# A change to a kernel

A Trainium2 kernel in Tile. Each change is traced through the code before it is run; then its result is given, and at the end why.

## The inputs

From the reference program:

~~~python
D_MODEL = 1024
BATCH = 1
SEQ = 1024
DEPTH = 1
CHUNK = 64
Q_BLOCK = 128
POOL_WINDOWS = (2, 4, 8, 16)
N_POOL_GROUPS = len(POOL_WINDOWS)
POOL_GROUP_DIM = D_MODEL // 8
POOL_DIM = N_POOL_GROUPS * POOL_GROUP_DIM
N_HEADS = 8
HEAD_DIM = D_MODEL // 16
V_HEAD_DIM = 2 * HEAD_DIM
QK_DIM = N_HEADS * 2 * HEAD_DIM
V_DIM = N_HEADS * V_HEAD_DIM
IN_DIM = POOL_DIM + 2 * QK_DIM + V_DIM
D_FF = 4 * D_MODEL
N_BRANCHES = 2
EPS = 1e-6
kernel_name = "hybrid_pool_diffattn_gated_encoder"
_drawn_inputs = setup_inputs
def setup_inputs(seed: int = 0) -> dict:
    key = jax.random.key(seed)
    ks = jax.random.split(key, 20)
    f32 = jnp.float32
    def nrm(k, shape, fan_in):
        return jax.random.normal(k, shape, f32) * (fan_in ** -0.5)
    def gain(k, shape):
        return 1.0 + 0.05 * jax.random.normal(k, shape, f32)
    return {
        "x": jax.random.normal(ks[0], (BATCH, SEQ, D_MODEL), f32),
        "g_mix": gain(ks[1], (DEPTH, D_MODEL)),
        "w_in": nrm(ks[2], (DEPTH, D_MODEL, IN_DIM), D_MODEL),
        "w_pool_grp": nrm(ks[3], (DEPTH, N_POOL_GROUPS, POOL_GROUP_DIM, POOL_GROUP_DIM), POOL_GROUP_DIM),
        "pool_scale": gain(ks[4], (DEPTH, POOL_DIM)),
        "g_q": gain(ks[5], (DEPTH, HEAD_DIM)),
        "g_k": gain(ks[6], (DEPTH, HEAD_DIM)),
        "lambda_qk": 0.1 * jax.random.normal(ks[7], (DEPTH, 4, HEAD_DIM), f32),
        "g_sub": gain(ks[8], (DEPTH, V_HEAD_DIM)),
        "w_branch_pool": nrm(ks[9], (DEPTH, POOL_DIM, D_MODEL), POOL_DIM),
        "w_branch_attn": nrm(ks[10], (DEPTH, V_DIM, D_MODEL), V_DIM),
        "w_gate": nrm(ks[11], (DEPTH, D_MODEL, N_BRANCHES * D_MODEL), D_MODEL),
        "b_gate": 0.01 * jax.random.normal(ks[12], (DEPTH, N_BRANCHES * D_MODEL), f32),
        "w_out": nrm(ks[13], (DEPTH, D_MODEL, D_MODEL), D_MODEL),
        "g_ffn": gain(ks[14], (DEPTH, D_MODEL)),
        "w_up": nrm(ks[15], (DEPTH, D_MODEL, D_FF), D_MODEL),
        "w_down": nrm(ks[16], (DEPTH, D_FF, D_MODEL), D_FF),
    }
def setup_inputs(seed=0):
    import zlib
    import numpy as np
    out = dict(_drawn_inputs(seed))
    spreads = {}
    factors = {'pool_scale': 2.671, 'g_q': 2.828, 'g_k': 2.782, 'g_sub': 2.739, 'b_gate': 8.0}
    for name, (base, spread) in spreads.items():
        noise = np.random.default_rng([zlib.crc32(name.encode()), seed]).standard_normal(out[name].shape)
        drawn = base * np.exp(spread * noise) if base else spread * noise
        out[name] = __import__('jax').numpy.asarray(drawn.astype(out[name].dtype))
    for name, factor in factors.items():
        out[name] = (out[name] * factor).astype(out[name].dtype)
    return out
~~~

## The kernel

This version passes the check below. Parts that the changes do not touch are left out, as marked.

~~~python
from contextlib import ExitStack, contextmanager
import concourse.bass as bass
import concourse.tile as tile
from concourse import mybir
from concourse.masks import make_identity
from concourse._compat import with_exitstack
F32 = mybir.dt.float32
F32R = mybir.dt.float32r
I32 = mybir.dt.int32
AF = mybir.ActivationFunctionType
ALU = mybir.AluOpType
AX = mybir.AxisListType
PSUM = bass.MemoryType.PSUM
DRAM = bass.MemoryType.DRAM
P = 128
S = 1024
D = 1024
NT = S // P
NK = D // P
H = 8
HD = 64
POOLD = 512
WINDOWS = (2, 4, 8, 16)
EPS = 1e-6
MASKED = 1.0e30
BIG = 3.0e38
LAMBDA_INIT = 0.2
N_U, N_W, N_RAW, N_V = 10, 8, 2, 6
N_FW, N_FR, N_GO, N_FO = 4, 4, 3, 2
N_Q, N_QN = 2, 2
N_Z, N_F, N_S, N_T = 2, 1, 2, 2
N_YU = 5
N_QKVW = 8 * H
N_AHEAD_B, N_AHEAD_A = 5, 3
PREP_AT = (10,14,18,22)
START = "x0 g w0 w1 w2u w3u x1 n0 c s0p s1 x2 s2p s3 x3 p"
NX = [-2, -1, 0, 0, 0, 1, 2, 3]
LX = [-2, -2, -2, -2, 0, 0, 1, 1]
FU = 170
N_SC = 8
N_GP = 1
FIRST_ACT = (
# ... lines 43 to 45 left out
FIRST_DVE = (
# ... lines 47 to 49 left out
FIRST_PE = "z00 tr10"
G_DIST, G_COLS = 1, 2
ON_DVE = "5674"
PACE, FILL = (2, 66), 48
N_OWN = 48
O = "B1 C2 H6 D3 R7 E4 F5 W-2 A0"
ORDER = [(w[0], int(w[1:])) for w in O.split()]
G_FIRST = 3
LATE = 700
# ... lines 59 to 81 left out
):
# ... lines 83 to 87 left out
    const = ctx.enter_context(tc.tile_pool(name="const", bufs=1))
    units = ctx.enter_context(tc.tile_pool(name="units", bufs=1))
    dram = ctx.enter_context(tc.tile_pool(name="dram", bufs=1, space=DRAM))
    mix = ctx.enter_context(ExitStack())
    hp0 = [mix.enter_context(tc.tile_pool(name=f"hp0{i}", bufs=4)) for i in "ab"]
    hp1 = [mix.enter_context(tc.tile_pool(name=f"hp1{i}", bufs=4)) for i in "ab"]
    rpool = mix.enter_context(tc.tile_pool(name="rpool", bufs=N_RAW))
    fp = mix.enter_context(tc.tile_pool(name="fp", bufs=1))
    hd = mix.enter_context(ExitStack())
    wpools = [hd.enter_context(tc.tile_pool(name="wq", bufs=N_W))]
    fos = hd.enter_context(ExitStack())
    fop = fos.enter_context(tc.tile_pool(name="fop", bufs=N_FO))
    attn = mix.enter_context(ExitStack())
    up = attn.enter_context(tc.tile_pool(name="up", bufs=N_U, side="right"))
    ph = attn.enter_context(ExitStack())
    sq_pool = ph.enter_context(tc.tile_pool(name="sq", bufs=1, side="right"))
    sp = ph.enter_context(tc.tile_pool(name="sp", bufs=1, side="right"))
    fqs = attn.enter_context(ExitStack())
    fq = fqs.enter_context(tc.tile_pool(name="fq", bufs=1, side="right"))
    ps_z = mix.enter_context(tc.tile_pool(name="ps_z", bufs=N_Z, space=PSUM))
    ps_f = mix.enter_context(tc.tile_pool(name="ps_f", bufs=N_F, space=PSUM))
    hcount = [0, 0]
    def htile(shape, dt, name, th):
        hcount[th] += 1
        return (hp1 if th else hp0)[(hcount[th] - 1) // 4 % 2].tile(shape, dt, tag="H", name=name)
    def ut(shape, dt, name):
        return up.tile(shape, dt, tag="U", name=name)
    def raw(shape, name):
        return rpool.tile(shape, F32, tag="raw", name=name)
    def f(ap):
        return ap.bitcast(F32)
    marks = {}
    def split(hi, lo, src, lo_eng=None, key=None):
        a = nc.scalar.copy(hi, src)
        b = (lo_eng or nc.vector).tensor_tensor(lo, src, f(hi), op=ALU.subtract)
        if key:
            marks[key + "h"], marks[key + "l"] = a.ins, b.ins
        return b
    def queue_behind(ins, first):
        tc.add_manual_dep(
            ins, first.name,
            mybir.DependencyInfo(mybir.DependencyClass.NoSync, mybir.DependencyReason.DATA),
            reason="issue order",
        )
    def in_turn(keys):
        keys = keys.split()
        for a, b in zip(keys, keys[1:]):
            queue_behind(marks[b], marks[a])
    def mm3(ps, lhs_hi, lhs_lo, rhs_hi, rhs_lo, first, last, more=False):
        kw = {"skip_group_check": True} if more else {}
        nc.tensor.matmul(ps, lhs_hi, rhs_hi, start=first, stop=False, **kw)
        nc.tensor.matmul(ps, lhs_hi, rhs_lo, start=False, stop=False, **kw)
        return nc.tensor.matmul(ps, lhs_lo, rhs_hi, start=False, stop=last, **kw).ins
    def wt(shape, name):
        return wpools[-1].tile(shape, F32R, tag="W", name=name)
    def fw_tile(shape, name):
        return fp.tile(shape, F32R, tag="fw", name=name, bufs=N_FW)
    def fo_tile(name):
        return fop.tile([P, 576], F32, tag="fo", name=name)
    def go_tile(name):
        return fp.tile([P, 512], F32, tag="go", name=name, bufs=N_GO)
    def fr_tile(shape, name):
        return fp.tile(shape, F32, tag="fr", name=name, bufs=N_FR)
    def fu_tile(name):
        return fq.tile([P, S], F32, tag="fu", name=name)
    def load_cols2(src, c0, name, tile_fn):
        rw = raw([P, 4, 2 * P], f"r{name}")
        nc.sync.dma_start(rw, src[0 : 4 * P, c0 : c0 + 2 * P].rearrange("(kk p) c -> p kk c", p=P))
        ws = []
        for j in range(2):
            w = tile_fn([P, 2, 4, P], f"w{name}_{j}")
            split(w[:, 0], w[:, 1], rw[:, :, j * P : (j + 1) * P], nc.gpsimd)
            ws.append([w])
        return ws
    def load_rows(src, r0, c0, name, tile_fn):
        rw = raw([P, 2, 512], f"r{name}")
        nc.sync.dma_start(rw, src[r0 : r0 + 2 * P, c0 : c0 + 512].rearrange("(kk p) c -> p kk c", p=P))
        ws = []
        for j in range(2):
            w = tile_fn([P, 2, 512], f"w{name}_{j}")
            split(w[:, 0], w[:, 1], rw[:, j, :])
            ws.append(w)
        return ws
    def proj_T(ps, ws, rhs, th, nk=NK):
        for k in range(nk):
            w = ws[k // 4]
            r_hi, r_lo = rhs(k, th)
            mm3(ps, w[:, 0, k % 4, :], w[:, 1, k % 4, :], r_hi, r_lo, k == 0, k == nk - 1)
        return ps
    def split_halves(rw, name, tile_fn):
        ts = []
        for th in range(2):
            t = tile_fn([P, 2, 512], F32R, f"{name}_{th}", th)
            split(t[:, 0, :], t[:, 1, :], rw[:, th * 512 : (th + 1) * 512])
            ts.append(t)
        return ts
    def load_split(src, r0, name, tile_fn):
        rw = raw([P, S], f"r{name}")
        loaded[name] = nc.sync.dma_start(rw, src[r0 : r0 + P, :]).ins
        return split_halves(rw, name, tile_fn)
    def y_scaled(d, rbs):
        rw = wpools[-1].tile([P, S], F32, tag="W", name=f"ry{d}")
        nc.sync.dma_start(rw, y_dram[d * P : (d + 1) * P, :])
        n = S // len(rbs)
        for i, rb in enumerate(rbs):
            js = slice(i * n, (i + 1) * n)
            nc.sync.dma_start(rb, r_dram[d][js].partition_broadcast(P))
            nc.vector.scalar_tensor_tensor(rw[:, js], rw[:, js], gs, rb, op0=ALU.mult, op1=ALU.mult)
        return rw
    def pair(t):
        return t[:, 0, :], t[:, 1, :]
    def branch_pool(d, ws, ps_fn):
        gs_ = [gate_half(d, th) for th in range(2)]
        for th in range(2):
            ps = proj_T(ps_fn(f"bp{d}_{th}"), ws, lambda k, th: pair(ypT[k][th]), th, nk=4)
            nc.vector.tensor_tensor(mp[d, th], ps, gs_[th], op=ALU.mult)
    identf = units.tile([P, P], F32, name="identf")
    make_identity(nc, identf)
    mhalf = const.tile([P, NT], F32, name="mhalf")
    nc.gpsimd.memset(mhalf, -0.5)
    ones = units.tile([P, P], F32R, name="ones")
    nc.gpsimd.memset(f(ones), 1.0)
    inv = const.tile([P, 16], F32, name="inv")
    for i in range(16):
        nc.gpsimd.memset(inv[:, i : i + 1], 1.0 / (i + 1))
    cols = const.tile([P, 24], F32, name="cols")
    gs = const.tile([P, 1], F32, name="gs")
    zero = const.tile([P, 1], F32, name="zero")
    y_dram = dram.tile([D, S], F32, name="y_dram")
    r_dram = dram.tile([H, S], F32, name="r_dram")
    p_dram = dram.tile([POOLD, S], F32, name="p_dram")
    g_dram = dram.tile([NK, P, 4, 512], F32, name="g_dram")
    s_dram = dram.tile([NK, 3, P, 4, P], F32, name="s_dram")
    yd = dram.tile([S, D], F32, name="yd")
    def rsq(dst, ss, n, c):
        first = nc.vector.tensor_scalar(dst, ss, c, EPS, op0=ALU.mult, op1=ALU.add).ins
        nc.gpsimd.tensor_tensor(dst, dst, mhalf[:, :n], op=ALU.pow)
        return first
    def norm_transpose(xt, gb, t, dst, hn, small, banks, halves=False):
        th, c0 = t // 4, (t % 4) * P
        ss = small.tile([P, 1], F32, tag="ss", name=f"ss{t}", bufs=2)
        rs = small.tile([P, 1], F32, tag="rs", name=f"rs{t}", bufs=2)
        if halves:
            s1 = small.tile([P, 1], F32, tag="ss1", name=f"ss1{t}")
# ... lines 232 to 241 left out
        for j in range(2):
# ... lines 243 to 247 left out
            ps = trp.tile([P, 512], F32, tag=trtag, name=f"hps{t}_{j}")
# ... lines 249 to 253 left out
            for i in range(2):
                kp = 2 * j + i
                src = ps[:, i * 256 : (i + 1) * 256].rearrange("p (a b) -> p a b", a=2)
                split(
                    dst[kp, th, 0][:, :, c0 : c0 + P], dst[kp, th, 1][:, :, c0 : c0 + P], src, key=f"T{t}{kp}"
                )
    def alloc_T(tile_fn, prefix, th):
        return {
            (kp, th, hl): tile_fn([P, 2, 512], F32R, f"{prefix}{kp}_{th}_{hl}", th)
            for kp in range(NK // 2)
            for hl in range(2)
        }
    with ExitStack() as pps:
        ps_s = pps.enter_context(tc.tile_pool(name="ps_s", bufs=N_S, space=PSUM))
        ps_o = pps.enter_context(tc.tile_pool(name="ps_o", bufs=1, space=PSUM))
        ps_t = pps.enter_context(tc.tile_pool(name="ps_t", bufs=N_T, space=PSUM))
        def s1(shape, dt, name, tag, bufs=1):
            return sq_pool.tile(shape, dt, tag=tag, name=name, bufs=bufs)
        xs, x_loads = {}, []
        def utf(shape, name):
            return ut(shape, F32, name)
        def kv_tiles(h):
            K = [ut([P, 2, 512], F32R, f"K{h}_{i}") for i in range(2)]
            V = [ut([P, 4, 2, P], F32R, f"V{h}_{i}") for i in range(2)]
            KV[h] = (K, V)
        def load_x(t):
            xs[t] = ut([P, D], F32, f"x{t}")
            for c in range(0, D, 512 if t == 0 else D):
                e = c + 512 if t == 0 else D
                x_loads.append(nc.sync.dma_start(xs[t][:, c:e], x[t * P : (t + 1) * P, c:e]).ins)
# ... lines 284 to 286 left out
        def load_w(h, kp, raw_fn=raw):
            rw = raw_fn([P, 2, 384], f"rqkv{h}_{kp}")
            for i in range(2):
                marks[f"lw{h}{2 * kp + i}"] = nc.sync.dma_start(
                    rw[:, i, :].rearrange("p (s c) -> p s c", s=3),
                    w_qkv[:, 2 * kp + i, :, h * P : (h + 1) * P],
                ).ins
            raws[h, kp] = rw
        def norm_x(t):
            if t % 4 == 0:
                hT.update(alloc_T(htile, "hT", t // 4))
            if FU >> t & 1:
                hn = fu_tile(f"hn{t}")
            else:
                hn = ut([P, D], F32, f"hn{t}")
            banks = [(ps_t, "tr"), (ps_s, "sc")][: 2 if t < N_SC else 1]
            gb = g_ps if t < N_GP else [gmb[:, 0:512], gmb[:, 512:D]]
            norm_transpose(xs.pop(t), gb, t, hT, hn, sp, banks, t == 0)
        def split_w(h, kp, eng):
            rw = raws.pop((h, kp))
            for i in range(2):
                w = wt([P, 2, 384], f"wqkv{h}_{2 * kp + i}")
                split(w[:, 0, :], w[:, 1, :], rw[:, i, :], eng, "" if h else f"w{2 * kp + i}")
                Wh.setdefault(h, []).append(w)
        KV = {}
        hT = {}
        for w in START.split():
# ... lines 314 to 324 left out
            elif w[0] == "p":
                gqk = sp.tile([P, 2, HD], F32, name="gqk")
# ... lines 327 to 333 left out
            elif w[0] == "g":
# ... lines 335 to 338 left out
                g_ps = [pool.tile([P, 512], F32, tag=tag, name=f"g_ps{tag}") for pool, tag in banks]
                for j, ps in enumerate(g_ps):
                    nc.tensor.matmul(ps, f(ones)[0:1, :], g_row[0:1, j * 512 : (j + 1) * 512], start=True, stop=True)
        rows = sp.tile([32, P], F32, name="rows")
# ... lines 343 to 348 left out
        def distances():
            di = ut([P, S], I32, "di")
            nc.gpsimd.iota(di, pattern=[[-1, S]], base=S - P, channel_multiplier=1)
            nc.scalar.activation(dist, di, AF.Abs)
            nc.gpsimd.memset(dist[0:64, S - 64 : S], MASKED)
        def columns():
            cols_ps = ps_t.tile([P, 512], F32, tag="tr", name="cols_ps")
            nc.tensor.transpose(cols_ps[:, 0:32], rows, identf[0:32, 0:32])
            nc.vector.tensor_copy(cols, cols_ps[:, 0:24])
            nc.vector.tensor_scalar(gs, cols[:, 20:21], 1.0 - LAMBDA_INIT, None, op0=ALU.mult)
        def small_params():
            marks["gg"] = nc.vector.scalar_tensor_tensor(
                gg, gqk[:, 0, :], HD ** -0.5, gqk[:, 1, :], op0=ALU.mult, op1=ALU.mult
            ).ins
            marks["lp"] = nc.vector.tensor_tensor(lp, lqk[:, 0:4:2, :], lqk[:, 1:4:2, :], op=ALU.mult).ins
            marks["ls"] = nc.vector.tensor_reduce(ls, lp, axis=AX.X, op=ALU.add).ins
            marks["lx"] = nc.scalar.activation(ls, ls, AF.Exp).ins
            marks["nl"] = nc.vector.scalar_tensor_tensor(
                nlam, ls[:, 1:2], -LAMBDA_INIT, ls[:, 0:1], op0=ALU.add, op1=ALU.subtract
            ).ins
        sq = sp.tile([P, 4, HD + 1], F32, name="sq")
        nc.gpsimd.memset(sq[:, :, HD : HD + 1], EPS)
        gg = sp.tile([P, HD], F32, name="gg")
        lp = sp.tile([P, 2, HD], F32, name="lp")
        ls = sp.tile([P, 2], F32, name="ls")
        nlam = sp.tile([P, 1], F32, name="nlam")
# ... lines 375 to 377 left out
        SS = {}
        gghs = {}
        def head_start(h):
            gghs[h] = sp.tile([P, HD], F32, tag="ggh", name=f"ggh{h}", bufs=2)
            nc.gpsimd.tensor_scalar(gghs[h], gg, -(2.0 ** (h + 1)), None, op0=ALU.mult)
            kv_tiles(h)
            Zs[h] = sp.tile([P, 2, NT], F32, tag="Z", name=f"Z{h}", bufs=2)
            SS[h] = sp.tile([P, NT], F32, tag="SS", name=f"SS{h}", bufs=2)
        def stage_qkv(h, t):
            th, c0 = t // 4, (t % 4) * P
            z = ps_z.tile([P, 512], F32, tag="z", name=f"z{h}_{t}")
            st[h, t] = {"z": z}
            for k in range(NK):
                l_hi = hT[k // 2, th, 0][:, k % 2, c0 : c0 + P]
                l_lo = hT[k // 2, th, 1][:, k % 2, c0 : c0 + P]
                w = Wh[h][k]
                marks[f"z{h}{t}"] = mm3(z[:, 0:384], l_hi, l_lo, w[:, 0, :], w[:, 1, :], k == 0, k == NK - 1)
                yield
        def stage_prep(h, t):
# ... lines 397 to 399 left out
            ms = sp.tile([P, 4], F32, tag="ms", name=f"ms{h}_{t}", bufs=3)
# ... lines 401 to 419 left out
        def stage_qkT(h, t):
            th, c0 = t // 4, (t % 4) * P
            K, qn = KV[h][0][th], st[h, t]["qn"]
            tr = ps_t.tile([P, 512], F32, tag="tr", name=f"tk{h}_{t}")
# ... lines 424 to 427 left out
            Q = s1([P, 2, 2, P], F32R, f"Q{h}_{t}", "Q", N_Q)
# ... lines 429 to 438 left out
        def stage_scores(h, t):
            K, Q = KV[h][0], st[h, t]["Q"]
# ... lines 441 to 446 left out
            nm = sp.tile([P, 2, 2], F32, tag="nm", name=f"nm{h}_{t}", bufs=3)
            Z = Zs[h]
            o0 = S - P - P * t
            for i in range(2):
                last = None
                for c in range(0, n, 512):
                    w = min(512, n - c)
                    sc = ps_s.tile([P, 512], F32, tag="sc", name=f"sc{h}_{t}_{i}_{c}")
# ... lines 455 to 475 left out
            cf = sp.tile([P, 1], F32, tag="cf", name=f"cf{h}_{t}", bufs=3)
# ... lines 477 to 485 left out
        def new_AT(h, p):
            ATs[h, p] = [ut([P, 2, 2, 256], F32R, f"AT{h}_{p}_{j}") for j in range(p + 1)]
        def stage_aT(h, t):
# ... lines 489 to 493 left out
            for j in range((t + 4) // 4):
                nb = min(4, t + 1 - 4 * j)
                ta = ps_t.tile([P, 512], F32, tag="tr", name=f"ta{h}_{t}_{j}")
# ... lines 497 to 508 left out
        def stage_pv(h, p):
            V, rooms = KV[h][1], ATs.pop((h, p))
            po = ps_o.tile([P, 512], F32, tag="o", name=f"po{h}_{p}")
# ... lines 512 to 535 left out
        def stage_ssq(h, p):
            po, oq, oqs = st.pop((h, p, "o"))
            nc.tensor.matmul(po[:, 256:512], ones, oqs[:, 0, :], start=True, stop=False)
            nc.tensor.matmul(po[:, 256:512], ones, oqs[:, 1, :], start=False, stop=True)
            for i in range(2):
                nc.vector.tensor_tensor_reduce(
                    out=oq[:, i * P : (i + 1) * P], in0=po[:, 256 + i * P : 256 + (i + 1) * P], in1=identf,
                    scale=1.0, scalar=0.0, op0=ALU.mult, op1=ALU.add,
                    accum_out=SS[h][:, 2 * p + i : 2 * p + i + 1],
                )
            yield
        def stage_norm(h):
            rz = sp.tile([P, NT], F32, tag="rz", name=f"rz{h}")
            r = sp.tile([P, NT], F32, tag="r", name=f"r{h}")
# ... lines 550 to 555 left out
            tr = ps_t.tile([P, 512], F32, tag="tr", name=f"trr{h}")
            nc.tensor.transpose(tr[0:NT, 0:P], r, identf)
            rT = sp.tile([NT, P], F32, tag="rT", name=f"rT{h}")
# ... lines 559 to 563 left out
        N = H * NT
# ... lines 565 to 588 left out
        for g in range(-2, N + 8):
            for t in range(4, NT):
                if LX[t] == g:
                    load_x(t)
            for t in range(1, NT):
                if NX[t] == g:
                    norm_x(t)
# ... lines 596 to 600 left out
            for tok in ORDER:
                if tok not in gens:
                    i = g - tok[1]
                    gens[tok] = stage(tok[0], i) if 0 <= i < N else iter(())
                here = tc.cur_priority
                if tok[0] in "HR" and i == N - 1:
                    tc.cur_priority += LATE
                next(gens[tok], None)
                if tc.cur_priority > here + LATE // 2:
                    tc.cur_priority -= LATE
# ... lines 611 to 615 left out
    def fill_w(src, c0, name):
        ws = []
        for j in range(2):
            rw = fr_tile([P, 4, P], f"fr{name}_{j}")
            nc.sync.dma_start(rw, block(src, c0, j))
            ws.append(digits(rw, f"fw{name}_{j}"))
        return ws
    def block(src, c0, j):
        return src[j * 512 : (j + 1) * 512, c0 : c0 + P].rearrange("(kk p) c -> p kk c", p=P)
    def digits(rw, name, eng=nc.gpsimd):
        w = fw_tile([P, 2, 4, P], name)
        stored["lo"] = split(w[:, 0], w[:, 1], rw, eng).ins
        return w
    nfill = [0, 0]
    done = [0.0]
    def paced(cost):
        slot = int(PACE[0] + done[0] * (PACE[1] - PACE[0]) / FILL)
        done[0] += cost
        if slot >= H * NT:
            return ExitStack()
        return tc.issue_after(marks[f"z{slot // NT}{slot % NT}"])
    def fill_bank(name):
        nfill[0] += 1
        if nfill[0] > N_OWN:
            nfill[1] += 1
            if nfill[1] % 3:
                return ps_z.tile([P, 512], F32, tag="z", name=name)
        return ps_f.tile([P, 512], F32, tag="f", name=name)
    def fill_proj(ws, th, name):
        ps = fill_bank(name)
        for k in range(NK):
            w = ws[k // 4]
            mm3(
                ps, w[:, 0, k % 4, :], w[:, 1, k % 4, :],
                hT[k // 2, th, 0][:, k % 2, :], hT[k // 2, th, 1][:, k % 2, :], k == 0, k == NK - 1,
            )
        return ps
    def pool_group(g):
        win = WINDOWS[g]
        ws = fill_w(w_in, g * P, f"pool{g}")
        rg = fr_tile([P, P], f"rgrp{g}")
        nc.sync.dma_start(rg, w_pool_grp[g])
        wg = fq.tile([P, 2, P], F32R, tag="wg", name=f"wgrp{g}")
        split(wg[:, 0, :], wg[:, 1, :], rg, nc.gpsimd)
        u = fu_tile(f"u{g}")
        for th in range(2):
# ... lines 662 to 675 left out
            if th == 0:
                e = win - 1
                nc.vector.tensor_tensor(cur[:, 0:e], cur[:, 0:e], inv[:, 0:e], op=ALU.mult)
                nc.vector.tensor_tensor(cur[:, 0:e], cur[:, 0:e], src[:, 0:e], op=ALU.subtract)
            e += n0
            nc.vector.scalar_tensor_tensor(
                cur[:, e:n], cur[:, e:n], 1.0 / win, src[:, e:n], op0=ALU.mult, op1=ALU.subtract
            )
            m = fq.tile([P, 2, 512], F32R, tag="mx", name=f"mix{g}_{th}")
            split(m[:, 0, :], m[:, 1, :], cur[:, n0:n])
            yield
            ps = fill_bank(f"yp{g}_{th}")
            mm3(ps, wg[:, 0, :], wg[:, 1, :], m[:, 0, :], m[:, 1, :], True, True)
            yp = go_tile(f"yps{g}_{th}")
            nc.scalar.activation(yp, ps, AF.Copy, scale=cols[:, 16 + g : 17 + g])
            nc.scalar.dma_start(p_dram[g * P : (g + 1) * P, th * 512 : (th + 1) * 512], yp)
    T = {}
    QUARTERS = {"11": (0, 0), "12": (0, 1), "21": (2, 0), "22": (2, 1)}
    def side(name, k):
        if name in QUARTERS:
            kp, th = QUARTERS[name]
            return tuple(hT[kp + k // 2, th, i][:, k % 2, :] for i in range(2))
        return T[name][k]
    def form(name, a, b, op):
        for k in range(4):
            hi, lo = (fr_tile([P, 512], f"t{name}{k}{i}") for i in "hl")
            (ah, al), (bh, bl) = side(a, k), side(b, k)
            nc.gpsimd.tensor_tensor(hi, f(ah), f(bh), op=op)
            nc.gpsimd.tensor_tensor(lo, f(al), f(bl), op=op)
            nc.vector.tensor_tensor(hi, hi, lo, op=ALU.add)
            if name == "T2":
                t = tuple(wt([P, 512], f"T{name}_{k}{i}") for i in "hl")
            elif name == "T4":
                t = tuple(hT[2 + k // 2, 0, i][:, k % 2, :] for i in range(2))
            else:
                t = tpools[k // 2].tile([P, 2, 512], F32R, tag="T", name=f"T{name}_{k}")
                t = t[:, 0, :], t[:, 1, :]
            split(t[0], t[1], hi)
            T.setdefault(name, []).append(t)
    SIDES_G = {
        "1": ("11", "11"), "2": ("12", "21"), "3": ("S4", "22"), "5": ("S1", "T1"),
        "6": ("S2", "T2"), "7": ("S3", "T3"), "4": ("22", "T4"),
    }
    def raw_block(p, name):
        r = fr_tile([P, 4, P], f"fr{p}_{name}")
        nc.sync.dma_start(r, block(w_gate, (2 * p + int(name[0]) - 1) * P, int(name[1]) - 1))
        return r
    def side_w(p, name):
        if name == "22":
            return raw_block(p, name)
        r = fr_tile([P, 4, P], f"fr{p}_{name}")
        nc.sync.dma_start(r, s_dram[p, "S123".index(name[1]) - 1])
        return r
    def weight_sums(p):
        a11, a12, a21, a22 = (raw_block(p, n) for n in ("11", "12", "21", "22"))
        yield a11
        yield a12
        def made(i, o, x_, y_, op):
            nc.gpsimd.tensor_tensor(o, x_, y_, op=op)
            if i is not None:
                nc.gpsimd.dma_start(s_dram[p, i], o)
        made(0, a22, a21, a22, ALU.add)
        made(2, a21, a11, a21, ALU.subtract)
        made(1, a11, a22, a11, ALU.subtract)
        made(None, a12, a12, a11, ALU.subtract)
        yield a12
    def gate_product(p, j, ps, src=None, more=False):
        a, b = SIDES_G[j]
        r = src or side_w(p, a)
        w = digits(r, f"fwg{p}_{a}", nc.vector if j in ON_DVE else nc.gpsimd)
        for k in range(4):
            hi, lo = side(b, k)
            mm3(ps, w[:, 0, k, :], w[:, 1, k, :], hi, lo, not more and k == 0, k == 3, more)
        return ps
    def part(p, slot):
        t = go_tile(f"gp{p}_{slot}")
        nc.sync.dma_start(t, g_dram[p, :, slot, :])
        return t
    def plus(p, slot, ps, src, bias, dst=None):
        dst = dst or src
        if bias is None:
            nc.vector.tensor_tensor(dst, ps, src, op=ALU.add)
        else:
            c = 2 * p + bias
            nc.vector.scalar_tensor_tensor(dst, ps, cols[:, c : c + 1], src, op0=ALU.add, op1=ALU.add)
        nc.sync.dma_start(g_dram[p, :, slot, :], dst)
    def gates():
        for p in range(NK):
            for j, r in zip("123", weight_sums(p)):
                with paced(1):
                    ps = gate_product(p, j, fill_bank(f"g{p}_{j}"), r)
                if j == "1":
                    x1 = go_tile(f"gx{p}")
                    nc.scalar.copy(x1, ps)
                    nc.scalar.dma_start(g_dram[p, :, 2, :], x1)
                else:
                    plus(p, int(j) - 2, ps, x1, 0, go_tile(f"go{p}_{j}"))
                yield
    def fifth(p):
        a, b = part(p, 1), part(p, 2)
        with paced(1):
            ps = gate_product(p, "5", fill_bank(f"g{p}_5"))
        plus(p, 1, ps, a, None)
        plus(p, 3, ps, b, 1)
    def last_products(pairs, between):
        banks = {p: fill_bank(f"g{p}_") for p in pairs}
        for n, (j, slot, bias) in enumerate((("6", 1, None), ("7", 3, None), ("4", 2, 1))):
            for p in pairs:
                src = part(p, slot)
                plus(p, slot, gate_product(p, j, banks[p], None, n > 0), src, bias)
            if between:
                between.pop(0)()
    stored = {}
    loaded = {}
    wa_dram = dram.tile([28, P, 2, 512], F32, name="wa_dram")
    ORDER_BA = [(j, kk) for j in "1267543" for kk in range(4)]
    def weight_unit(src, digits, kk, ch):
        cs = slice(ch * 256, (ch + 1) * 256)
        q = fq.tile([P, 4, 256], F32, tag="mx", name=f"wq{kk}_{ch}")
# ... lines 795 to 800 left out
        buf = fu_tile(f"wd{kk}_{ch}").rearrange("p (s h c) -> p s h c", s=2, h=2)
        def put(j, a):
            d = buf[:, nput[0] % 2]
            nput[0] += 1
            nc.scalar.copy(d[:, 0, :].bitcast(F32R), a)
            nc.vector.tensor_tensor(d[:, 1, :].bitcast(F32R), a, d[:, 0, :], op=ALU.subtract)
            nc.sync.dma_start(digits[ORDER_BA.index((j, kk))][:, :, cs], d)
        def minus(o, x_, y_):
            nc.vector.tensor_tensor(o, x_, y_, op=ALU.subtract)
        nput = [0]
        put("1", a11)
        minus(a21, a11, a21)
        put("7", a21)
        put("2", a12)
        minus(a21, a22, a21)
        put("6", a21)
        put("4", a22)
        minus(a12, a12, a21)
        put("3", a12)
        nc.vector.tensor_tensor(a11, a11, a21, op=ALU.add)
        put("5", a11)
    gate_units = gates()
    steps = [0]
    units_left = [(kk, ch) for kk in range(2) for ch in range(2)]
    def gate_step():
        more = next(gate_units, "end") != "end"
        steps[0] += 1
        if steps[0] in PREP_AT:
            prepare_weights()
        return more
    def prepare_weights():
        with tc.issue_after(stored["lo"]):
            weight_unit(w_branch_attn, wa_dram, *units_left.pop(0))
    with tc.issue_after(first_loads[-1]):
        with tc.issue_after(marks["T22h"]):
            gate_step()
        for _ in range(G_FIRST - 1):
            gate_step()
    for g in range(4):
        for _ in pool_group(g):
# ... lines 841 to 843 left out
    assert not units_left
# ... lines 845 to 847 left out
    tpools = [
        ts[0].enter_context(tc.tile_pool(name="ta", bufs=2, reuse_waits="tile")),
        ts[1].enter_context(tc.tile_pool(name="tb", bufs=2, side="right", reuse_waits="tile")),
    ]
    form("T1", "12", "11", ALU.subtract)
    for p in range(NK):
        fifth(p)
    form("T2", "22", "T1", ALU.subtract)
    forms = [lambda: form("T3", "22", "12", ALU.subtract), lambda: form("T4", "21", "T2", ALU.subtract)]
    last_products((0, 1, 2), forms)
    last_products((3, 4, 5), None)
    last_products((6, 7), None)
    for st_ in (ts[1], ph, hd):
        st_.close()
    wpools.append(mix.enter_context(tc.tile_pool(name="wl", bufs=N_W, reuse_waits="tile")))
    vpool = attn.enter_context(tc.tile_pool(name="vpool", bufs=1, side="right", reuse_waits="tile"))
    fq = attn.enter_context(tc.tile_pool(name="rf", bufs=1, side="right", reuse_waits="tile"))
    pb = mix.enter_context(tc.tile_pool(name="pb", bufs=5, space=PSUM))
    nbank = [0, 0]
    def bank(name):
        nbank[0] += 1
        i = nbank[0] % 8
        if 1 <= i <= 3:
            return (ps_f if i == 3 else ps_z).tile([P, 512], F32, tag="f" if i == 3 else "z", name=name)
        return pb.tile([P, 512], F32, tag="b", name=name)
    def ypt_tile(shape, dt, name, th):
        return htile(shape, dt, name, 0)
    def tmp(name):
        nbank[1] += 1
        return fr_tile([P, 512], name) if nbank[1] % 7 % 2 == 0 else go_tile(name)
    def gate_half(r0, th):
        gt = tmp(f"g{r0}_{th}")
        loaded[f"g{r0}_{th}"] = nc.sync.dma_start(
            gt, g_dram[r0 // 2, :, r0 % 2 * 2 + th, :]
        ).ins
        nc.scalar.activation(gt, gt, AF.Sigmoid, bias=zero)
        return gt
    def row_factors(d):
        return [fq.tile([P, S], F32, tag=("fu", "mx")[d % 2], name=f"rb{d}")]
    ws_bp = {0: load_cols2(w_branch_pool, 0, "bp0", wt)}
    yr, mp, mT = {}, {}, {}
    for d in range(NK - 2):
        yr[d] = y_scaled(d, row_factors(d))
    ypT = [load_split(p_dram, g * P, f"ypT{g}", ypt_tile) for g in range(4)]
    def ys_of(kk):
        return [yr[kk + j][:, i * 512 : (i + 1) * 512] for i, j in ((0, 0), (0, 4), (1, 0), (1, 4))]
    def first_sums(kk):
        b11, b21, b12, b22 = ys_of(kk)
        nc.vector.tensor_tensor(b12, b22, b12, op=ALU.subtract)
        nc.vector.tensor_tensor(sums[kk], b12, b11, op=ALU.add)
    def second_sums(kk):
        b11, b21, b12, b22 = ys_of(kk)
        nc.vector.tensor_tensor(b11, b22, sums[kk], op=ALU.subtract)
        nc.vector.tensor_tensor(b21, b21, sums[kk], op=ALU.subtract)
    def slabs(tiles):
        return [t[:, i, :] for t in tiles for i in range(2)]
    def up_slab(name):
        return ut([P, 2, 512], F32, name)
    def h_slab(name):
        return hp0[1].tile([P, 2, 512], F32, tag="H", name=name)
# ... lines 908 to 911 left out
    def load_wr(k):
        wr[k] = ut([P, S], F32, f"wr{k}")
        nc.sync.dma_start(wr[k], w_branch_attn[k * P : (k + 1) * P, :])
    def ws_of(kk):
        return [wr[kk + j][:, i * 512 : (i + 1) * 512] for i, j in ((0, 0), (0, 4), (1, 0), (1, 4))]
    def first_weight_sums(kk):
        a11, a12, a21, a22 = ws_of(kk)
        nc.vector.tensor_tensor(a21, a11, a21, op=ALU.subtract)
        nc.vector.tensor_tensor(s2s[kk], a22, a21, op=ALU.subtract)
    def second_weight_sums(kk):
        a11, a12, a21, a22 = ws_of(kk)
        nc.vector.tensor_tensor(a11, s2s[kk], a11, op=ALU.add)
        nc.vector.tensor_tensor(a12, a12, s2s[kk], op=ALU.subtract)
    def load_a(n):
        j, kk = ORDER_BA[n]
        wa_ba[n] = wa = first_a[n] if n < 4 else (ut if n > 23 else fw_tile_)([P, 2, 512], F32R, f"wa{n}")
        if kk < 2:
            with tc.issue_after(loaded["g7_1" if n > 3 else "g5_0"]):
                nc.sync.dma_start(f(wa), wa_dram[n])
            return
        a11, a12, a21, a22 = ws_of(kk)
        a = {"1": a11, "2": a12, "6": s2s[kk], "5": a11, "7": a21, "4": a22, "3": a12}[j]
        split(wa[:, 0, :], wa[:, 1, :], a)
        if j == "2":
            second_weight_sums(kk)
    def fw_tile_(shape, dt, name):
        return fw_tile(shape, name)
    def split_b(n):
        j, kk = ORDER_BA[n]
        b11, b21, b12, b22 = ys_of(kk)
        b = {"1": b11, "2": b21, "6": sums.get(kk), "5": b11, "7": b12, "4": b21, "3": b22}[j]
        yb_ba[n] = yb = vpool.tile([P, 2, 512], F32R, tag="B", name=f"yb{n}", bufs=6)
        split(yb[:, 0, :], yb[:, 1, :], b)
        if j == "2":
            first_sums(kk)
            second_sums(kk)
    def ba_step(banks, n):
        j, kk = ORDER_BA[n]
        wa, yb = wa_ba.pop(n), yb_ba.pop(n)
        acc = j in "6543"
        for dd in range(4):
            c = slice(dd * P, (dd + 1) * P)
            mm3(
                banks[dd], wa[:, 0, c], wa[:, 1, c], yb[:, 0, :], yb[:, 1, :],
                not acc and kk == 0, kk == 3, acc,
            )
    def gated(d, th, c, src=None):
        nc.vector.tensor_tensor(c, src or c, gate_half(NK + d, th), op=ALU.mult)
        nc.vector.tensor_tensor(c, c, mp[d, th], op=ALU.add)
    def merged(d, th, c):
        mT[d, th] = t = (hp1[1 - d // 4] if th else hp0[d // 4]).tile([P, 2, 512], F32R, tag="H", name=f"mT{d}_{th}")
        split(t[:, 0, :], t[:, 1, :], c)
    for i, (a_, th) in enumerate(((0, 0), (2, 0), (4, 1), (6, 1), (4, 0), (6, 0), (0, 1), (2, 1))):
        t = hp1[i // 4].tile([P, 2, 512], F32, tag="H", name=f"mp{a_}_{th}")
# ... lines 966 to 986 left out
    def copies(name, banks, tiles):
        kept_ba[name] = slabs(tiles)
        for c, ps in zip(kept_ba[name], banks):
            nc.scalar.copy(c, ps)
    def plus(name, banks):
        for c, ps in zip(kept_ba[name], banks):
            nc.vector.tensor_tensor(c, ps, c, op=ALU.add)
        return list(enumerate(kept_ba[name]))
# ... lines 995 to 1026 left out
    def pool_of(stack, name, bufs, space=None, side=None):
        kw = {} if space is None else {"space": space}
        return stack.enter_context(
            tc.tile_pool(name=name, bufs=bufs, reuse_waits="tile", side=side, **kw)
        )
    def add(eng, out_, a, b):
        eng.tensor_tensor(out_, a, b, op=ALU.add)
    def sub(eng, out_, a, b):
        eng.tensor_tensor(out_, a, b, op=ALU.subtract)
# ... lines 1036 to 1038 left out
    edge = ctx.enter_context(tc.tile_pool(name="edge", bufs=1, side="right"))
    nc.gpsimd.memset(edge.tile([P, 120], F32, name="edge"), 0.0)
# ... lines 1041 to 1043 left out
    py = pool_of(norms, "py", 4, side="right")
    nt = pool_of(norms, "nt", 1, side="right")
    Bq = {
        q: tuple(nb_pool.tile([P, 4, 512], F32R, tag="h", name=f"B{q}{i}") for i in "hl")
        for q in ("11", "21")
    }
    gfb = nt.tile([P, D], F32, name="gfb")
# ... lines 1051 to 1053 left out
    def out_proj(ws, t, dh):
        th, c0 = t // 4, (t % 4) * P
        cs = slice(dh * 512, (dh + 1) * 512)
        if t not in y:
            y[t] = py.tile([P, D], F32, tag="y", name=f"y{t}")
        nc.sync.dma_start(y[t][:, cs], x[t * P : (t + 1) * P, cs])
        if th:
            ps = pb.tile([P, 512], F32, tag="b", name=f"op{t}_{dh}")
# ... lines 1062 to 1071 left out
    def w_room(shape, name):
        return wpools[-1].tile(shape, F32R, tag="W", name=name)
    def h_room(shape, name):
        return hp0[1].tile(shape, F32R, tag="H", name=name)
    def w_out_half(dh, tag, rooms):
        ws = {}
        for d in (4, 6, 0, 2) if tag else (0, 2, 4, 6):
            ws[d], ws[d + 1] = load_rows(w_out, d * P, dh * 512, f"o{tag}{dh}_{d}", rooms[d // 4])
        return ws
    def b_split(q, c0, src, eng):
        hi, lo = Bq[q]
        split(hi[:, :, c0 : c0 + P], lo[:, :, c0 : c0 + P], src, eng)
    last = {}
    def norm_token(t, bank_fn):
        ss = const.tile([P, 2], F32, tag="nss", name=f"nss{t}", bufs=2)
        rs = const.tile([P, 1], F32, tag="nrs", name=f"nrs{t}", bufs=2)
# ... lines 1088 to 1110 left out
    nd = dram.tile([2, 4, P, 4, P], F32, name="nd")
    def first_half(t):
        b11, b21 = norm_token(t, lambda j, name: bank(name))
        b_split("11", t * P, b11, dve)
        b_split("21", t * P, b21, dve)
        r11, d21 = (tmp(f"{n}_{t}").rearrange("p (a b) -> p a b", a=4) for n in ("r11", "d21"))
        nc.scalar.copy(r11, b11)
        sub(dve, d21, b21, r11)
        nc.sync.dma_start(nd[0, t], r11)
        nc.sync.dma_start(nd[1, t], d21)
# ... lines 1121 to 1146 left out
    def ev(name, shape=(P, 512)):
        return e1.tile(list(shape), F32, tag="ev", name=name)
    for q in ("T2", "T1", "T3", "22", "T4"):
        Bq[q] = tuple(hpT[q].tile([P, 4, 512], F32R, tag="h", name=f"B{q}{i}") for i in "hl")
    kept_b = {}
    T1s = {}
    def second_half(t, between=None):
# ... lines 1154 to 1157 left out
        b12, b22 = norm_token(t, lambda j, name: bm.tile([P, 512], F32, tag="ZWY"[j], name=name))
# ... lines 1159 to 1189 left out
    NP = w_up.shape[1] // 256
    U_NAMES = ("11", "12", "22", "S1", "S2", "S3", "S4")
    ud = {
        (n, q): dram.tile([P, 2, 512], F32, name=f"ud{n}_{q}") for n in U_NAMES for q in range(NP // 2)
    }
    SIDES = {
# ... lines 1196 to 1198 left out
    ADDS = "673"
    def u_product(ps, j, a):
        hi, lo = Bq[SIDES[j][1]]
        for k in range(4):
            mm3(
                ps, a[:, 0, k, :], a[:, 1, k, :], hi[:, k, :], lo[:, k, :],
                j not in ADDS and k == 0, k == 3, j in ADDS,
            )
    def a_op(p, name, src, eng):
        a = (pw1 if name == "11" else pw).tile([P, 2, 4, P], F32R, tag="op", name=f"A{name}_{p}")
        last[f"A{name}_{p}"] = split(a[:, 0], a[:, 1], src, eng).ins
        return a
    def up_pair(p):
        cols_p = w_up[:, p * 2 * P : (p + 1) * 2 * P].rearrange("(kk p) (i c) -> i p kk c", p=P, i=2)
        def load(i, pool_):
            r = pool_.tile([P, NK, P], F32, tag="rw", name=f"wu{p}_{i}")
            nc.sync.dma_start(r, cols_p[i])
            return {f"{i + 1}{j + 1}": r[:, 4 * j : 4 * j + 4, :] for j in range(2)}
        A = load(0, pr1)
        X = bx.tile([P, 512], F32, tag="X", name=f"X{p}", bufs=4)
        Y = (bm if p % 2 else bx).tile([P, 512], F32, tag="Y", name=f"Y{p}")
# ... lines 1220 to 1223 left out
        C = {}
        def finish(q, ps, part):
            r = ev(f"u{q}_{p}")
            last[f"u{q}_{p}"] = dve.tensor_tensor(r, ps, part, op=ALU.add).ins
            nc.scalar.activation(r, r, AF.Relu)
            nc.scalar.activation(r, r, AF.Square)
            C[q] = r
        def store(name, src, queue=nc.sync):
            queue.dma_start(ud[name, p // 2][:, p % 2, :], src)
# ... lines 1233 to 1237 left out
        S1, S2, S3, S4 = (
            (e2 if p % 3 or i > 2 else es).tile([P, 4, P], F32, tag="sm", name=f"s{i}_{p}")
# ... lines 1240 to 1247 left out
        Z = zp.tile([P, 512], F32, tag=zt, name=f"Z{p}", bufs=zb)
# ... lines 1249 to 1258 left out
        W = bm.tile([P, 512], F32, tag="W", name=f"W{p}")
# ... lines 1260 to 1283 left out
    AHEAD = 4
    body = [now, now]
    def first_pairs():
        here, tc.cur_priority = tc.cur_priority, now
        next(pairs[0])
        next(pairs[0])
        body[0] = tc.cur_priority
        tc.cur_priority += 40
        next(pairs[1])
        body[1] = tc.cur_priority
        tc.cur_priority = here
        return last["x1"], last["u11_1"]
# ... lines 1296 to 1313 left out
    for _ in pairs[0]:
# ... lines 1315 to 1324 left out
        for _ in pairs[p]:
# ... lines 1326 to 1338 left out
    NQ = NP // 2
    T1s, T2s = {}, {}
    def kept(tag, q):
        return pd.tile([P, 2, 512], F32, tag=tag, name=f"{tag}_{q}", bufs=NQ)
    def keep(name):
        return pd.tile([P, 512], F32, tag="kp", name=name, bufs=12)
    def quarter(j, q, ab, dh):
        nraw[1] += j not in "1t"
        first = q % 4 < 2 if j == "1" else j != "t" and nraw[1] % 3 == 0
        r = prws[0 if first else 1].tile([P, 2, 512], F32, tag="rw", name=f"wd{j}_{q}_{ab}{dh}")
        nc.sync.dma_start(r, wd[ab, :, q, :, dh * 512 : (dh + 1) * 512])
        return r
# ... lines 1351 to 1369 left out
        b21 = quarter(j, q, 1, 0)
        sub(dve, b21, b21, T2s[q])
        return b21
    b11 = {}
    def t1_made(q):
        b12 = quarter("t", q, 0, 1)
        T1s[q] = kept("T1", q)
        sub(dve, T1s[q], b12, b11.pop(q))
    def operands(j, q):
        nraw[0] += 1
        ur = purs[nraw[0] > 2 and nraw[0] % 2].tile([P, 2, 512], F32, tag="ur", name=f"ur{j}_{q}")
        nc.sync.dma_start(ur, ud[SIDES[j][0], q])
        out_ = []
        for n, src, pool_ in (("u", ur, puo), ("w", second(j, q), pwo)):
            hi, lo = (pool_.tile([P, 2, 512], F32R, tag="op", name=f"{n}{j}_{q}{x}") for x in "hl")
            split(hi, lo, src, dve)
            out_ += [hi, lo]
        return out_
    ends = NQ - 1, NQ - 3
    def d_step(banks, j, q, ops, ts):
        uh, ul, wh, wl = ops
        for i in range(2):
            for t in ts:
                c = slice(t * P, (t + 1) * P)
                mm3(
                    banks[t], uh[:, i, c], ul[:, i, c], wh[:, i, :], wl[:, i, :],
                    j not in ADDS and q == 0 and i == 0, q == ends[(j, t) == ("4", 3)] and i == 1, j in ADDS,
                )
    def operands_behind(j, q):
        if (j, q) != ("1", 3):
            return operands(j, q)
        with tc.issue_after(last[f"u12_{NP - 1}"]):
            return operands(j, q)
    def last_step(ps, j, q, ops, half):
        uh, ul, wh, wl = ops
        c, cs = slice(3 * P, 4 * P), slice(half * 256, half * 256 + 256)
        for i in range(2):
            mm3(
                ps, uh[:, i, c], ul[:, i, c], wh[:, i, cs], wl[:, i, cs],
                half == 1 and q == NQ - 2 and i == 0, q == NQ - 1 and i == 1, half == 0,
            )
    def d_product(banks, j, final=None, early={}):
        for q in range(NQ - 2 if final else NQ):
            d_step(banks, j, q, early.get(q) or operands_behind(j, q), range(4))
# ... lines 1414 to 1426 left out
    def residual(name, t, dh):
        r = pd.tile([P, 512], F32, tag="yr", name=f"{name}{t}{dh}", bufs=3)
        nc.sync.dma_start(r, yd[t * P : (t + 1) * P, dh * 512 : (dh + 1) * 512])
        return r
    def with_residual(banks, name, th, dh):
        got = []
        for t in range(4):
            k = keep(f"{name}{t}")
            add(dve, k, banks[t], residual(name, 4 * th + t, dh))
            got.append(k)
        return got
    def finish_out(banks, parts, th, dh, rest=None):
        for t in range(4):
            add(dve, parts[t], banks[t], parts[t])
            r0 = (4 * th + t) * P
            c0 = dh * 512
            if rest is None or t < 3:
                nc.sync.dma_start(out[r0 : r0 + P, c0 : c0 + 512], parts[t])
                continue
            nc.sync.dma_start(out[r0 : r0 + P, c0 : c0 + 256], parts[t][:, 0:256])
            add(dve, parts[t][:, 256:512], rest[:, 256:512], parts[t][:, 256:512])
            nc.sync.dma_start(out[r0 : r0 + P, c0 + 256 : c0 + 512], parts[t][:, 256:512])
    def four(tag):
        return [bd.tile([P, 512], F32, tag=tag, name=f"D{tag}{t}", bufs=4) for t in range(4)]
# ... lines 1451 to 1458 left out
    DX = four("a")
    d_product(DX, "1", early=early)
    x1 = with_residual(DX, "x1y", 0, 0)
    DY = four("b")
# ... lines 1463 to 1466 left out
    DZ = four("b")
# ... lines 1468 to 1474 left out
    DV = four("a")
    rest = bd.tile([P, 512], F32, tag="b", name="Drest", bufs=4)
    d_product(DV, "4", rest)
    finish_out(DV, U3, 1, 0, rest)
_INS = [
# ... lines 1480 to 1482 left out
_OUTS = [((1, 1024, 1024), "float32")]
def kernel(**inputs):
# ... lines 1485 to 1491 left out
    for name in _INS:
        a = _np.ascontiguousarray(inputs[name])
        arrays[f"in_{name}_dram"] = a
        args.append(nc.dram_tensor(f"in_{name}_dram", a.shape, _mybir.dt.from_np(a.dtype), kind="ExternalInput").ap())
    for i, (shape, dtype) in enumerate(_OUTS):
        dt = _mybir.dt.from_np(_np.dtype(dtype))
        args.append(nc.dram_tensor(f"out_{i}_dram", shape, dt, kind="ExternalOutput").ap())
# ... lines 1499 to 1504 left out
~~~

## The check

Each version is built for the chip and then run in the instruction-level simulator with its race detector on. The run must end, and the outputs must be finite and agree with the reference within bounds. A version can fail by a data race, a semaphore race, a deadlock, NaN or inf, wrong values, a read of memory that it has not written, or a refusal by the build. The simulator fills memory that was never written with NaN and refuses most reads of bytes that still belong to an earlier tile. Tile gives a tile its slot at its first write; tiles of one tag take their slots in the order in which the code first writes them, while other ready work may be reordered; a deadlock over slots is found when the kernel is built.

## Change 1, to the kernel above

~~~diff
--- before.py
+++ after.py
@@ -32,7 +32,7 @@
 N_YU = 5
 N_QKVW = 8 * H
 N_AHEAD_B, N_AHEAD_A = 5, 3
-PREP_AT = (10,14,18,22)
+PREP_AT = (3, 6, 9, 12)
 START = "x0 g w0 w1 w2u w3u x1 n0 c s0p s1 x2 s2p s3 x3 p"
 NX = [-2, -1, 0, 0, 0, 1, 2, 3]
 LX = [-2, -2, -2, -2, 0, 0, 1, 1]
@@ -51,10 +51,11 @@
 G_DIST, G_COLS = 1, 2
 ON_DVE = "5674"
 PACE, FILL = (2, 66), 48
+FORM_AT = 10, 11, 13, 14, 16, 18, 20, 22
 N_OWN = 48
 O = "B1 C2 H6 D3 R7 E4 F5 W-2 A0"
 ORDER = [(w[0], int(w[1:])) for w in O.split()]
-G_FIRST = 3
+G_FIRST = 12
 LATE = 700
 N_OP, N_E1, N_E2, N_R1, N_R2 = 8, 11, 6, 4, 3
 @with_exitstack
@@ -217,6 +218,7 @@
     r_dram = dram.tile([H, S], F32, name="r_dram")
     p_dram = dram.tile([POOLD, S], F32, name="p_dram")
     g_dram = dram.tile([NK, P, 4, 512], F32, name="g_dram")
+    t_dram = dram.tile([4, 4, P, 2, 512], F32, name="t_dram")
     s_dram = dram.tile([NK, 3, P, 4, P], F32, name="s_dram")
     yd = dram.tile([S, D], F32, name="yd")
     def rsq(dst, ss, n, c):
@@ -631,7 +633,7 @@
     def paced(cost):
         slot = int(PACE[0] + done[0] * (PACE[1] - PACE[0]) / FILL)
         done[0] += cost
-        if slot >= H * NT:
+        if not 0 <= slot < H * NT:
             return ExitStack()
         return tc.issue_after(marks[f"z{slot // NT}{slot % NT}"])
     def fill_bank(name):
@@ -696,21 +698,48 @@
             kp, th = QUARTERS[name]
             return tuple(hT[kp + k // 2, th, i][:, k % 2, :] for i in range(2))
         return T[name][k]
-    def form(name, a, b, op):
+    def form(k):
+        def put(name, src):
+            t = fw_tile([P, 2, 512], f"T{name}_{k}")
+            split(t[:, 0, :], t[:, 1, :], src)
+            nc.sync.dma_start(t_dram["1234".index(name), k], f(t))
+        def sub_p(o, x_, y_):
+            nc.gpsimd.tensor_tensor(o, x_, y_, op=ALU.subtract)
+        def add_d(o, x_, y_):
+            nc.vector.tensor_tensor(o, x_, y_, op=ALU.add)
+        (b11, c11), (b12, c12), (b21, c21), (b22, c22) = (
+            tuple(f(i) for i in side(q, k)) for q in ("11", "12", "21", "22")
+        )
+        ta, tb = (fr_tile([P, 512], f"t{i}{k}") for i in "ab")
+        sub_p(ta, b22, b12)
+        sub_p(tb, c22, c12)
+        add_d(ta, ta, tb)
+        put("3", ta)
+        nc.gpsimd.tensor_tensor(tb, ta, b11, op=ALU.add)
+        add_d(tb, tb, c11)
+        put("2", tb)
+        yield
+        tc_, td = (fr_tile([P, 512], f"t{i}{k}") for i in "cd")
+        sub_p(tc_, b21, tb)
+        add_d(tc_, tc_, c21)
+        put("4", tc_)
+        td2 = tb
+        sub_p(td, b12, b11)
+        sub_p(td2, c12, c11)
+        add_d(td, td, td2)
+        put("1", td)
+        yield
+    def place(name):
         for k in range(4):
-            hi, lo = (fr_tile([P, 512], f"t{name}{k}{i}") for i in "hl")
-            (ah, al), (bh, bl) = side(a, k), side(b, k)
-            nc.gpsimd.tensor_tensor(hi, f(ah), f(bh), op=op)
-            nc.gpsimd.tensor_tensor(lo, f(al), f(bl), op=op)
-            nc.vector.tensor_tensor(hi, hi, lo, op=ALU.add)
             if name == "T2":
                 t = tuple(wt([P, 512], f"T{name}_{k}{i}") for i in "hl")
-            elif name == "T4":
-                t = tuple(hT[2 + k // 2, 0, i][:, k % 2, :] for i in range(2))
+            elif name in ("T1", "T3"):
+                r = tpools[k // 2].tile([P, 2, 512], F32R, tag="T", name=f"T{name}_{k}")
+                t = r[:, 0, :], r[:, 1, :]
             else:
-                t = tpools[k // 2].tile([P, 2, 512], F32R, tag="T", name=f"T{name}_{k}")
-                t = t[:, 0, :], t[:, 1, :]
-            split(t[0], t[1], hi)
+                t = tuple(hT[k // 2, 1, i][:, k % 2, :] for i in range(2))
+            for i in range(2):
+                nc.sync.dma_start(f(t[i]), t_dram["1234".index(name[1]), k, :, i, :])
             T.setdefault(name, []).append(t)
     SIDES_G = {
         "1": ("11", "11"), "2": ("12", "21"), "3": ("S4", "22"), "5": ("S1", "T1"),
@@ -821,12 +850,15 @@
         put("5", a11)
     gate_units = gates()
     steps = [0]
+    form_steps = (None for k in range(4) for _ in form(k))
     units_left = [(kk, ch) for kk in range(2) for ch in range(2)]
     def gate_step():
         more = next(gate_units, "end") != "end"
         steps[0] += 1
         if steps[0] in PREP_AT:
             prepare_weights()
+        if steps[0] in FORM_AT:
+            next(form_steps, None)
         return more
     def prepare_weights():
         with tc.issue_after(stored["lo"]):
@@ -841,7 +873,7 @@
             gate_step()
     while gate_step():
         pass
-    assert not units_left
+    assert not units_left and next(form_steps, 0) == 0
     fqs.close()
     fos.close()
     ts = [hd.enter_context(ExitStack()), attn.enter_context(ExitStack())]
@@ -849,11 +881,11 @@
         ts[0].enter_context(tc.tile_pool(name="ta", bufs=2, reuse_waits="tile")),
         ts[1].enter_context(tc.tile_pool(name="tb", bufs=2, side="right", reuse_waits="tile")),
     ]
-    form("T1", "12", "11", ALU.subtract)
+    place("T1")
     for p in range(NK):
         fifth(p)
-    form("T2", "22", "T1", ALU.subtract)
-    forms = [lambda: form("T3", "22", "12", ALU.subtract), lambda: form("T4", "21", "T2", ALU.subtract)]
+    place("T2")
+    forms = [lambda: place("T3"), lambda: place("T4")]
     last_products((0, 1, 2), forms)
     last_products((3, 4, 5), None)
     last_products((6, 7), None)
@@ -886,9 +918,9 @@
         return [fq.tile([P, S], F32, tag=("fu", "mx")[d % 2], name=f"rb{d}")]
     ws_bp = {0: load_cols2(w_branch_pool, 0, "bp0", wt)}
     yr, mp, mT = {}, {}, {}
+    ypT = [load_split(p_dram, g * P, f"ypT{g}", ypt_tile) for g in range(4)]
     for d in range(NK - 2):
         yr[d] = y_scaled(d, row_factors(d))
-    ypT = [load_split(p_dram, g * P, f"ypT{g}", ypt_tile) for g in range(4)]
     def ys_of(kk):
         return [yr[kk + j][:, i * 512 : (i + 1) * 512] for i, j in ((0, 0), (0, 4), (1, 0), (1, 4))]
     def first_sums(kk):
~~~

### Trace

1. The hunks, in order.
- `PREP_AT` becomes `(3, 6, 9, 12)`: moves the four `weight_unit` calls (tags `fu`, `mx`).
- `FORM_AT` is new: the step numbers at which a form phase is traced. `G_FIRST` goes 3 → 12.
- `t_dram` is new: [4, 4, P, 2, 512] in DRAM.
- `paced` gains the lower bound `0 <= slot`.
- `form(name, a, b, op)` becomes a generator `form(k)` with two phases. It uses tag `fr` (`ta`, `tb`, `tc_`, `td`), tag `fw` (four per k) and `t_dram`.
- `place(name)` loads T1..T4 from `t_dram` into `tpools`, `wt` tiles or `hT[k // 2, 1, i]`.
- `gate_step` advances `form_steps`; the assertion covers it too.
- The four `form` calls become `place` calls.
- `ypT` loads move in front of the `y_scaled` loop.

2. `PREP_AT`. Do four pops remain? `units_left` holds (0,0), (0,1), (1,0), (1,1); steps 3, 6, 9, 12 pop one each. `stored["lo"]` is set by `digits` in step 1, ahead of step 3. Part of `weight_unit` is left out. The count closes: `assert not units_left` holds.

3. `paced`. `done[0]` starts at 0.0 and `PACE[0]` is 2, so slot is never negative. The change alters nothing.

4. Algebra of `form(k)`. The old forms gave T1 = 12 − 11, T2 = 22 − T1, T3 = 22 − 12, T4 = 21 − T2. The new one gives `ta` = 22 − 12 (T3); `tb` = `ta` + b11 + c11 = 22 − 12 + 11 (T2); `tc_` = b21 − `tb` + c21 (T4); `td` = 12 − 11 (T1). All four agree. `td2 = tb` is overwritten after `sub_p(tc_, b21, tb)` has read it; both are accesses to one tile, which Tile orders. Operands are SBUF only, so GpSimd may access them.

5. `place`. Index `"1234".index(name[1])` matches `put`'s name; the DMA shapes are [P, 512] on both sides. T4 now lands in `hT[k // 2, 1, i]`, which is quarter "12" (kp 0, th 1). Does a later product read data quarter "12"? The second entries of `SIDES_G` are 11, 21, 22, T1, T2, T3, T4, so none does. Place T4 is traced after all forms, so nothing printed needs the old bytes.

6. Step numbering, needed for the slots. `gates()` yields once per product, so step n belongs to p = (n − 1) // 3 and j = (n − 1) % 3 + 1. `weight_sums(p)` is entered at steps 1, 4, 7, 10, 13, 16, 19, 22, and there takes four `fr` tiles at once: `a11, a12, a21, a22 = (raw_block(p, n) ...)`. In `gate_step` the gate part is traced first, then `next(form_steps, None)`. Each `next` runs one phase: step 10 k0 phase 1, 11 k0 phase 2, 13 and 14 k1, 16 and 18 k2, 20 and 22 k3.

7. Tag `fr` has four slots (`N_FR` = 4). First trip, step 10: p=3 occupies all four, and `ta`, `tb` come next in tag order. Is anything releasable without later work in the tag? The `made` calls allocate no `fr` tile. `made(0, a22, ...)`, `made(2, a21, ...)` and `made(1, a11, a22, a11)` need only the step-10 digits of a11, whose `fw` tile precedes T3_0's. Those calls, though traced in step 12, are other ready work. After them and their DMAs, a22 and a21 are done with. Two slots free up, just enough for `ta` and `tb`.
The remaining a11 and a12 wait for `made(None, a12, a12, a11)`, which needs step 11's digits of a12, whose `fw` tile follows T3_0 and T2_0. Those two puts need only `ta`, `tb`, so no cycle forms here.

8. Step 11, phase 2 of k0: `tc_` may take the slot of `ta`, which ends with the addition that makes `tb`. `td` may take the slot of `tc_` after `put("4", tc_)`. `tb` stays held until `add_d(td, td, td2)`. All complete without step 12. The tight first trip survives.

9. Middle trips. k1 at steps 13 and 14 repeats the pattern. k2 spans 16 to 18, with no `weight_sums` entry inside (the next is at 19). Pool groups may put `fill_w` tiles there; with a11, a12 and `tb` held one slot remains, and each `fr` tile of `fill_w` is transient (loaded, split into `fw`, released). The exact interleaving is left out, lines 841 to 843, but no printed demand there is simultaneous.

10. Last trip, k3: phase 1 at step 20, phase 2 at step 22. Is there a `weight_sums` entry between? Yes: step 22 = p 7, j "1", and its gate part is traced before phase 2. The `fr` first-write order is therefore: ..., `ta3`, `tb3`, (pool tiles, if any), a11', a12', a21', a22' of p=7, then `tc_3`, `td3`.

11. Who can give up a slot once `tb3` is live?
- `ta3` finishes by itself. All p=6 tiles finish by step 21's work. Three slots become free beside `tb3`.
- a11', a12', a21' take those three; their first writes are the DMAs in `raw_block`.
- a22' needs a fourth slot. The holders are `tb3`, a11', a12', a21'.
- `tb3` is last accessed in phase 2: `sub_p(tc_, b21, tb)` and `td2`. The first of those phase-2 accesses is itself the first write of `tc_3`, which in tag order stands behind a22'. So `tb3` cannot be released before a22' has its slot.
- a21' is read by `made(0, a22, a21, a22, ALU.add)`, which needs a22' loaded.
- a11' is read and rewritten by `made(1, a11, a22, a11, ...)`, which needs a22'.
- a12' is rewritten by `made(None, a12, a12, a11, ...)` from the a11' of `made(1)`, which needs a22'.
All four holders wait on a22', and a22' waits for one of them.

12. Can some exit break this? Would reordering bring `tc_3` forward? Tiles of one tag are first written in code order, so no; and it would need a free slot as well. Could `tb3` be a different tag? `fr_tile` gives `tag="fr"`, `bufs=N_FR` for every one. Could the step count be shifted by the hidden pool loop? `steps[0]` rises once per `gate_step`, in lockstep with `gate_units`, whoever calls it. FORM_AT 22 and the p=7 entry always coincide, with the gate part first. Extra pool tiles between only lengthen the queue. The passing version never held an `fr` tile across a `weight_sums` entry: its `form` ran after all gates. The cycle stands on every schedule.

13. The remaining places. `fw`: puts hold a slot only until their DMA is done, and a pool group holds two of four, so two remain. `ypT` first: `p_dram` is fully written by the pool groups before it, and `raw` rotates over two slots. No need to go further, since the build stops earlier.

14. Ranking. The arithmetic, DRAM staging and T4's new home look right. The certain fault is `tb` of k=3 held from step 20 to 22 across four `fr` allocations with four slots. The scheduler has no instruction that can free a slot, so the forecast is a slot deadlock reported when the kernel is built, ahead of any simulation.

Verdict before the run: it deadlocks (chance of passing: 4 in 100).

### Result

The version deadlocked.

~~~text
DeadlockException: Deadlock detected!
Tile fr7_22_7668 (needed by I-7669, InstDMACopy from kernel.py::750) is waiting for a slot of tag 'fr' of pool 'fp' (bufs=4); all of that tag's slots are held by fr7_11_7662, fr7_12_7664, fr7_21_7666, tb3_7615.
Tile TT3_0_8059 (needed by I-8060, InstDMACopy from kernel.py::742) is waiting for a slot of tag 'T' of pool 'ta' (bufs=2); all of that tag's slots are held by TT1_0_7757, TT1_1_7760.
Tile rypT2_8566 (needed by I-8567, InstDMACopy from kernel.py::187) is waiting for a slot of tag 'raw' of pool 'rpool' (bufs=2); all of that tag's slots are held by rbp0_8542, rypT1_8558.
Tile ypT1_0_8560 (needed by I-8561, InstTensorCopy from kernel.py::122) is waiting for a slot of tag 'H' of pool 'hp0a' (bufs=4); all of that tag's slots are held by hT1_0_0_176, hT1_0_1_177, ypT0_0_8552, ypT0_1_8555.
If the tiles on a line above must be live at the same time, raise bufs= for their tag or give some of them another tag.
  line 1531, in kernel: with _tile.TileContext(nc, schedule_with_timeline_sim=True) as tc:
~~~

## Trying a fix

Steps 10 to 12 of the trace found this. `fr7_22` is the fourth `raw_block` of step 22, and the message's holders `fr7_11`, `fr7_12`, `fr7_21` and `tb3` fill `N_FR = 4`. Both phases of `form(3)` must be traced between two `weight_sums` entries; only the last number of `FORM_AT` breaks that.

~~~diff
--- before.py
+++ after.py
@@ -52,5 +52,5 @@
 ON_DVE = "5674"
 PACE, FILL = (2, 66), 48
-FORM_AT = 10, 11, 13, 14, 16, 18, 20, 22
+FORM_AT = 10, 11, 13, 14, 16, 18, 20, 21
 N_OWN = 48
 O = "B1 C2 H6 D3 R7 E4 F5 W-2 A0"
~~~

Steps 20 and 21 both belong to p = 6, so `tb3` can end before `fr7_11` is written. Its phase 2 needs at most the slots that `ta3` and then `tc_3` give back. Eight numbers still exhaust `form_steps`. The `T`, `raw` and `H` lines of the message wait on the blocked gates and should go with them. The new risk is small; a race or wrong value in the new staging, hidden so far by the build failure, weighs more. Chance of passing: 80 in 100.

The patched version passed the check.

The run confirms that no slot cycle is left and that the version passes the check in the simulator; it was not run on a chip. The patch cures the fault and adds no order beyond moving k=3's second phase one step earlier, so it gives up only that spacing. "must be traced between two `weight_sums` entries" is too strong: that holds only while `tb3` shares four `fr` slots. No other printed phase pair spans an entry. No run tested the staging, T4's place or the `ypT` move alone.

## Why change 1 failed

An `fr` tile whose release needs an `fr` tile first written after a `weight_sums` entry, as `tb3` needs `tc_3`, may stay live across that entry only if enough slots remain for the four blocks taken there at once, since none of the four can end before `a22` is loaded. With `N_FR` at four, no such tile may stay live. The rule comes from the code and the message. Before the change, `form` ran after all gates, so its tiles met no such entry. The later message lines are likely only work queued behind the first.

On a chip. The build stops while the instructions are being ordered, so no program exists and nothing reaches a chip.

The trace in hindsight. Steps 10 and 11 decided it. Step 8 is false in "All complete without step 12": `ta0` and `tb0` get slots only when p=3's `a22` and `a21` are released by `made` calls traced in step 12, as step 7 itself says. No cycle follows, since those calls can run earlier than traced.

Step 12's "never held an `fr` tile across a `weight_sums` entry" rested partly on left-out lines of `pool_group`. Step 9 also left the pool interleaving open. The failing run confirms the k=3 cycle. The patched version shows that the `t_dram` staging, T4's place in `hT` and the earlier `ypT` loads pass this check together.

To carry over. When a computation is split into phases interleaved with another generator that shares a slot tag, list the tiles still live at each phase boundary and add those the other generator allocates before the next phase. A tile that can be released without any later tile of the tag need not be counted. Check the last group as well as the first, because uneven step numbers can put an entry inside only one of them.
